# A change to a kernel

A Trainium2 kernel in raw Bass for eight cores. Each change is traced through the code before it is run; then its result is given, and at the end why.

## The inputs

From the reference program:

~~~python
D_MODEL = 1024
BATCH = 1
SEQ = 512
DEPTH = 1
CHUNK = 64
Q_BLOCK = 128
DSA_WIDTH = D_MODEL // 2
DSA_HEAD_DIM = 64
DSA_HEADS = DSA_WIDTH // DSA_HEAD_DIM
IDX_HEADS = 8
IDX_DIM = 64
TOPK_MAX = 256
HG_WIDTH = D_MODEL - DSA_WIDTH
HG_DK = 128
HG_HEADS = HG_WIDTH // HG_DK
HG_DV = HG_WIDTH // HG_HEADS
D_FF = ((8 * D_MODEL // 3 + 255) // 256) * 256
ALPHA = (2.0 * DEPTH) ** 0.25
BETA = (8.0 * DEPTH) ** -0.25
LN_EPS = 1e-5
RMS_EPS = 1e-6
SPLIT_SIZES = (DSA_WIDTH, DSA_WIDTH, DSA_WIDTH, IDX_HEADS * IDX_DIM, IDX_DIM, IDX_HEADS,
               HG_HEADS * HG_DK, HG_HEADS * HG_DK, HG_WIDTH, HG_WIDTH)
D_PROJ = sum(SPLIT_SIZES)
kernel_name = "hybrid_dsa_hgrn2_deepnorm_block"
_drawn_inputs = setup_inputs
def setup_inputs(seed: int = 0) -> dict:
    key = jax.random.key(seed)
    keys = jax.random.split(key, 16)
    f32 = jnp.float32
    x = jax.random.normal(keys[0], (BATCH, SEQ, D_MODEL), f32)
    col_scale = []
    for j, s in enumerate(SPLIT_SIZES):
        col_scale.append(jnp.full((s,), BETA if j in (2, 8) else 1.0, f32))
    col_scale = jnp.concatenate(col_scale)
    w_in = jax.random.normal(keys[1], (DEPTH, D_MODEL, D_PROJ), f32) * (D_MODEL ** -0.5) * col_scale
    w_out = jax.random.normal(keys[2], (DEPTH, D_MODEL, D_MODEL), f32) * (D_MODEL ** -0.5) * BETA
    hg_lb_logits = 0.1 * jax.random.normal(keys[3], (DEPTH + 1, HG_HEADS * HG_DK), f32)
    hg_norm_g = 1.0 + 0.02 * jax.random.normal(keys[4], (DEPTH, HG_WIDTH), f32)
    ln1_g = 1.0 + 0.02 * jax.random.normal(keys[5], (DEPTH, D_MODEL), f32)
    ln1_b = 0.02 * jax.random.normal(keys[6], (DEPTH, D_MODEL), f32)
    w_gate = jax.random.normal(keys[7], (DEPTH, D_MODEL, D_FF), f32) * (D_MODEL ** -0.5) * BETA
    w_up = jax.random.normal(keys[8], (DEPTH, D_MODEL, D_FF), f32) * (D_MODEL ** -0.5) * BETA
    w_down = jax.random.normal(keys[9], (DEPTH, D_FF, D_MODEL), f32) * (D_FF ** -0.5) * BETA
    ln2_g = 1.0 + 0.02 * jax.random.normal(keys[10], (DEPTH, D_MODEL), f32)
    ln2_b = 0.02 * jax.random.normal(keys[11], (DEPTH, D_MODEL), f32)
    return {"x": x, "w_in": w_in, "w_out": w_out, "hg_lb_logits": hg_lb_logits,
            "hg_norm_g": hg_norm_g, "ln1_g": ln1_g, "ln1_b": ln1_b, "w_gate": w_gate,
            "w_up": w_up, "w_down": w_down, "ln2_g": ln2_g, "ln2_b": ln2_b}
def setup_inputs(seed=0):
    import zlib
    import numpy as np
    out = dict(_drawn_inputs(seed))
    spreads = {}
    factors = {'hg_lb_logits': 3.249,
     'hg_norm_g': 8.0,
     'ln1_g': 2.694,
     'ln1_b': 2.732,
     'ln2_g': 2.921,
     'ln2_b': 2.83}
    for name, (base, spread) in spreads.items():
        noise = np.random.default_rng([zlib.crc32(name.encode()), seed]).standard_normal(out[name].shape)
        drawn = base * np.exp(spread * noise) if base else spread * noise
        out[name] = __import__('jax').numpy.asarray(drawn.astype(out[name].dtype))
    for name, factor in factors.items():
        out[name] = (out[name] * factor).astype(out[name].dtype)
    return out
~~~

## The kernel

This version passes the check below. Parts that the changes do not touch are left out, as marked.

~~~python
from contextlib import ExitStack
import concourse.bass as bass
from concourse import mybir
F32 = mybir.dt.float32
F32R = mybir.dt.float32r
I32 = mybir.dt.int32
ALU = mybir.AluOpType
ACT = mybir.ActivationFunctionType
CORES = 8
P = 128
SEQ, D = 512, 1024
OWN = SEQ // CORES
PRIOR = SEQ - OWN
TILES = SEQ // P
KT = D // P
# ... lines 16 to 19 left out
CH = 64
# ... lines 21 to 23 left out
ALPHA = 2.0 ** 0.25
# ... lines 25 to 39 left out
SLABS = ([("in", "ik", 2048, 72)]
# ... lines 41 to 48 left out
NS = len(SLABS)
NDOWN = FT // 2
SPLIT = [n for n, s in enumerate(SLABS) if s[0] in ("in", "x")]
OWN_SLABS = [n for n, s in enumerate(SLABS) if s[0] == "own"]
VALUE0 = SLABS.index(("value", 3144, 0))
# ... lines 54 to 60 stand in the diff
USED = [n for n in range(OWN_SLABS[-1] + 1) if n != DK1] + [DK1] + list(range(OWN_SLABS[-1] + 1, NS))
FREED = [(s, None) for s in range(RING)]
for m in USED:
    FREED.append((FREED[m][0], m))
    if SLABS[m][:3] == ("in", "dk", 768):
        FREED += [(RING, DECAYED), (RING + 1, SCORED)]
    if SLABS[m][:3] == ("in", "dv", 0):
# ... lines 68 to 80 stand in the diff
    return 16 * sum(1 for m in range(n + 1) if slot_of(m) == slot_of(n))
UNITS = [(k, u, SLABS[n][1]) for k, n in enumerate(SPLIT) for u in range(2 if SLABS[n][3] == 256 else 1)]
# ... lines 83 to 90 stand in the diff
FIRST = [(0, 1), (1, 2), (2, 3), (3, 4), (4, 6), (6, 8)]
X_BY_DVE = 4
PIECE_OF = [i for i, (a, b) in enumerate(FIRST) for _ in range(a, b)]
X1T_BANK = (7, 4, 7, 4)
NORM_PIECES = ((0, 128), (128, 256), (256, 512))
AT_BANK = [2 * (h // 4) + h % 2 for h in range(HEADS)]
AT_HALF = [(0, 1, 1, 0)[h % 4] for h in range(HEADS)]
def slab_arrays(w_in, w_out, w_gate, w_up, w_down):
    import numpy as np
    rows = {"in": w_in[0].reshape(KT, P, -1), "out": w_out[0].reshape(KT, P, -1), "gate": w_gate[0].reshape(KT, P, -1),
            "up": w_up[0].reshape(KT, P, -1), "down": w_down[0].reshape(FT, P, -1)}
    made = {"in": [], "ik": [], "out": [], "ffn": [], "down": []}
    def beside(a, b):
        return np.stack([a, b], axis=1).transpose(2, 0, 1, 3).reshape(P, -1)
    for s in SLABS:
        if s[1] == "dv":
            made["in"].append(rows["in"][4 * s[2]:4 * s[2] + 4, :, 1024:1536].transpose(1, 0, 2).reshape(P, -1))
        elif s[0] == "in":
            w = rows["in"][:, :, s[2]:s[2] + s[3]]
            w = w.transpose(1, 0, 2)
            made["ik" if s[1] == "ik" else "in"].append(w.reshape(P, -1))
        elif s[0] == "value":
            made["in"].append(rows["in"][4 * s[2]:4 * s[2] + 4, :, s[1]:s[1] + 512].transpose(1, 0, 2).reshape(P, -1))
        elif s[0] == "own":
            two = rows["in"][2 * s[2]:2 * s[2] + 2]
            made["in"].append(beside(*(two[:, :, c:c + 512] for c in OWN_COLUMNS[s[1]])))
        elif s[0] == "out":
            two = rows["out"][OUT_TILES[2 * s[1]:2 * s[1] + 2]]
            made["out"].append(beside(two[:, :, 0:512], two[:, :, 512:D]))
        elif s[0] == "ffn":
            (c, w), n = CHUNKS[s[1]], ffn_tiles(s[1])
            tiles = FFN_TILES[n * s[2]:n * s[2] + n]
            made["ffn"].append(beside(rows["gate"][tiles][:, :, c:c + w], rows["up"][tiles][:, :, c:c + w]))
        elif s[0] == "down":
            two = rows["down"][2 * s[1]:2 * s[1] + 2]
            made["down"].append(beside(two[:, :, 0:512], two[:, :, 512:D]))
    return {name: np.ascontiguousarray(np.stack(v)) for name, v in made.items()}
def array_of(n):
    def name(m):
        kind = SLABS[m][0]
        return "ik" if SLABS[m][1] == "ik" else "in" if kind in ("own", "value") else kind
    return name(n), sum(1 for m in range(n) if name(m) == name(n))
def build(nc, first, absent, columns, params, slabs, out):
    with ExitStack() as ctx:
        def sem(name):
            return ctx.enter_context(nc.semaphore(name))
        top = [SCRATCH + 128]
        def at(name, shape, dt, offset):
            return nc.alloc_sbuf_tensor_at(name, shape, dt, offset=offset)
        def keep(name, shape, dt=F32):
            size = 4
            for s in shape[1:]:
                size *= s
            t = at(name, shape, dt, top[0])
            top[0] += (size + 31) // 32 * 32
            assert top[0] <= 229344, (name, top[0])
            return t
        ctx.enter_context(nc.sbuf_tensor("arena", [P, 56500], F32))
        ident = keep("ident", [P, P])
# ... lines 150 to 152 left out
        gone = keep("gone", [P, SEQ])
# ... lines 154 to 172 left out
        eps_rms = keep("eps_rms", [P, 1])
        warm = keep("warm", [P, 1])
        xT_at = top[0]
        xT_hi = keep("xT_hi", [P, KT, SEQ], F32R)
        xT_lo = keep("xT_lo", [P, KT, SEQ], F32R)
# ... lines 178 to 184 stand in the diff
        hf_hi = w_hi_flat.rearrange("p (k c) -> p k c", c=512)
        xo_at = top[0]
        xo = keep("xo", [P, KT, OWN])
        kk_at = top[0]
        kkT = keep("kkT", [P, HG, SEQ])
        G_at = top[0]
        GT = keep("GT", [P, HG, SEQ])
        yT_at = top[0]
        yT = keep("yT", [P, KT, HG * OWN])
        kT_at = top[0]
        kT = keep("kT", [P, PAIRS, SEQ])
        v_at = top[0]
        vN = keep("vN", [P, TILES, 512])
        bm_at = top[0]
# ... lines 199 to 210 left out
        AT_at = top[0]
        AT = keep("AT", [P, TILES, HG, OWN])
        AT_lo = at("AT_lo", [P, TILES, HG * OWN], F32R, AT_at)
        AT_hi = at("AT_hi", [P, TILES, HG * OWN], F32R, hq_at)
        o_rms = keep("o_rms", [P, 2])
        hgT = keep("hgT", [P, HG, OWN])
        aT = at("aT", [P, PAIRS, OWN], F32, own_q_at)
        first_raw = at("first_raw", [P, KT, 1024], F32, kk_at)
        hf_raw, x_raw = first_raw[:, :, 0:512], first_raw[:, :, 512:1024]
        hf_lo = at("hf_lo", [P, KT, 1024], F32R, kk_at)
# ... lines 221 to 227 stand in the diff
        pT = at("pT", [P, PAIRS, TILES, P], F32, xT_at)
        ik_lo = at("ik_lo", [P, SEQ], F32R, ik2_at)
        ik_hi = at("ik_hi", [P, SEQ], F32R, bm_at + 4096)
        iq_parts = at("iq_parts", [P, PAIRS, 2, OWN], F32R, bm_at + 6144)
        iq_hi = at("iq_hi", [P, PAIRS, OWN], F32R, score_at)
        own_n = at("own_n", [P, 512], F32, bm_at + 2048)
        x1 = at("x1", [P, 512], F32, ik2_at)
        o_n = at("o_n", [P, 2, P], F32, score_at)
# ... lines 236 to 253 stand in the diff
            sem(s) for s in ("const_step", "ident_ready", "ident_r_ready", "consts_ready"))
        xT_hi_done, xT_lo_done, xo_ready = (sem(s) for s in ("xT_hi_done", "xT_lo_done", "xo_ready"))
        unit_done, dv_done, unit_out = sem("unit_done"), sem("dv_done"), sem("unit_out")
        own_copied, own_ps, own_out = sem("own_copied"), sem("own_ps"), sem("own_out")
        iw_ready, iw_summed, ik_ready = sem("iw_ready"), sem("iw_summed"), sem("ik_ready")
        ik_hi_done, ik_lo_done, iq_step = sem("ik_hi_done"), sem("ik_lo_done"), sem("iq_step")
        idx_done, rel_done, acc_done, acc_shifted = (sem(s) for s in ("idx_done", "rel_done", "acc_done", "acc_shifted"))
        topk_step, mask_ready, mask_spread, bias_ready = (
            sem(s) for s in ("topk_step", "mask_ready", "mask_spread", "bias_ready"))
        lb_step, lb_exp = sem("lb_step"), sem("lb_exp")
        f_done, kk_done, ln_done, G_done = sem("f_done"), sem("kk_done"), sem("ln_done"), sem("G_done")
        suffix, own_kept, R_done, R_exp, kd_mul = (sem(s) for s in ("suffix", "own_kept", "R_done", "R_exp", "kd_mul"))
        prior_ps, prior_out = sem("prior_ps"), sem("prior_out")
        lev_sub, lev_exp, lev_mul, lev_ps, A_step = (
            sem(s) for s in ("lev_sub", "lev_exp", "lev_mul", "lev_ps", "A_step"))
        qg_exp, qg_mul = sem("qg_exp"), sem("qg_mul")
        A_hi_done, A_lo_done = sem("A_hi_done"), sem("A_lo_done")
        sq_done, rms_root, rms_done, o_normed, o_turned = (
            sem(s) for s in ("sq_done", "rms_root", "rms_done", "o_normed", "o_turned"))
        ln_root = sem("ln_root")
        hg_scaled, r_step = sem("hg_scaled"), sem("r_step")
        qk_done, masked, exp_done, rinv_done, normed = (
            sem(s) for s in ("qk_done", "masked", "exp_done", "rinv_done", "normed"))
        pT_done, pT_dve, pT_out, pv_done, aT_out = sem("pT_done"), sem("pT_dve"), sem("pT_out"), sem("pv_done"), sem("aT_out")
        sums_open, seeded, sum_half, ln_step, ln_norm = (sem(s) for s in ("sums_open", "seeded", "sum_half", "ln_step", "ln_norm"))
        stats_done, stats_spread = sem("stats_done"), sem("stats_spread")
        x1T_ps, x1T_act, x1T_dve, x1_step = sem("x1T_ps"), sem("x1T_act"), sem("x1T_dve"), sem("x1_step")
        silu_done, h_done, hT_out = (sem(s) for s in ("silu_done", "h_done", "hT_out"))
        last_step, stored, end_loaded = sem("last_step"), sem("stored"), sem("end_loaded")
        block = ctx.enter_context(nc.Block())
        def raw(n):
            s = slot_of(n)
            return ring[s][:] if s < RING else more[s - RING][:]
        def wait_slab(eng, n):
            eng.wait_ge(slab_loaded[slot_of(n)], loaded(n))
# ... lines 289 to 300 left out
        def ik_raw(n):
            return raw(n)[:, 0:KT * 72].rearrange("p (k c) -> p k c", c=72)[:, :, 0:DH]
# ... lines 303 to 305 left out
        def unit_bank(j):
# ... lines 307 to 309 left out
            if kind in ("dv", "y"):
                return {"dv": DV_BANK, "y": Y_BANK}[kind][OF_KIND[kind].index(j)]
# ... lines 312 to 318 left out
        def _(sp):
            def load(n):
                before = FREED[n][1]
# ... lines 322 to 334 left out
                if n == NS - 1:
                    sp.dma_start(raw(n)[:, 0:size // 2], slabs[name][row][:, 0:size // 2]).then_inc(slab_loaded[slot_of(n)], 16)
                    sp.dma_start(raw(n)[:, size // 2:size], slabs[name][row][:, size // 2:size]).then_inc(end_loaded, 16)
                else:
                    sp.dma_start(raw(n)[:, 0:size], slabs[name][row]).then_inc(slab_loaded[slot_of(n)], 16)
            for i, (a, b) in enumerate(FIRST):
                rows = first[a * P:b * P, :].rearrange("(p r) c -> p r c", r=b - a)
                sp.dma_start(first_raw[:, a:b, :], rows).then_inc(first_loaded[i], 16)
            sp.dma_start(small_t[:], columns).then_inc(small_loaded, 16)
            for n in range(OWN_SLABS[KT // 2]):
                load(n)
            sp.dma_start(gone[0:OWN, :], absent.partition_broadcast(OWN).rearrange("p a s -> p (a s)")
                         ).then_inc(gone_loaded, 16)
# ... lines 348 to 350 left out
            sp.dma_start(out[:, 0:256], x1[:, 0:256]).then_inc(stored, 16)
            sp.wait_ge(stored, 32)
        @block.tensor
        def _(pe):
            mm, turn = nc.tensor.matmul, nc.tensor.transpose
            def three(o, a_hi, a_lo, b_hi, b_lo, first, end):
                mm(o, a_hi, b_hi, start=first, stop=False)
                mm(o, a_hi, b_lo, start=False, stop=False)
                return mm(o, a_lo, b_hi, start=False, stop=end)
            def keep_warm(count):
# ... lines 361 to 372 stand in the diff
                s = slot_of(SPLIT[k])
                pe.wait_ge(lo_done, k + 1)
                if kind == "dk":
                    pe.wait_ge(hf_out, HG)
# ... lines 377 to 381 left out
                if kind == "y":
                    pe.wait_ge(A_lo_done, 1)
                    for part in range(2):
                        for i in range(TILES):
                            c = slice(i * 512 + (2 * u + part) * P, i * 512 + (2 * u + part + 1) * P)
                            last = three(ps[:, unit_bank(j), 256 * part:256 * part + 256], hi[:, c], lo[:, c],
                                         AT_hi[:, i, :], AT_lo[:, i, :], i == 0, i == TILES - 1)
                elif kind == "ik":
                    for kt in range(KT):
                        both = ik_w[:, kt * P:(kt + 1) * P]
                        mm(ps[:, IK_BANK, :], both, xT_hi[:, kt, :], start=kt == 0, stop=False)
                        last = mm(ps[:, IK_BANK, :], both, xT_lo[:, kt, :], start=False, stop=kt == KT - 1)
                else:
                    for kt in tiles:
                        c = slice((2 * kt + u) * P, (2 * kt + u + 1) * P)
# ... lines 397 to 400 left out
            def value_products(kts):
                for kt in kts:
                    k = UNITS[OF_KIND["dv"][2 * (kt // 4)]][0]
                    pe.wait_ge(lo_done, k + 1)
                    c = slice(kt % 4 * 512, kt % 4 * 512 + 512)
                    for i in range(TILES):
# ... lines 407 to 415 left out
                        if kt == KT - 1 and i < TILES - 1:
# ... lines 417 to 419 left out
            def first_units():
                for kt in range(KT):
                    c = [slice(512 * kt + P * h, 512 * kt + P * (h + 1)) for h in range(HG)]
                    pe.wait_ge(first_hi, PIECE_OF[kt] + 1)
                    wait_x_hi(pe, kt)
                    if kt < KT - 1:
                        for h in range(HG):
                            mm(ps[:, h, :], w_hi_flat[:, c[h]], xT_hi[:, kt, :], start=kt == 0, stop=False)
                    pe.wait_ge(first_lo, PIECE_OF[kt] + 1)
                    pe.wait_ge(xT_lo_done, kt + 1)
                    for h in range(HG):
                        if kt == KT - 1:
                            mm(ps[:, h, :], w_hi_flat[:, c[h]], xT_hi[:, kt, :], start=False, stop=False)
                        mm(ps[:, h, :], hf_lo[:, kt, P * h:P * (h + 1)], xT_hi[:, kt, :], start=False, stop=False)
                        last = mm(ps[:, h, :], w_hi_flat[:, c[h]], xT_lo[:, kt, :], start=False, stop=kt == KT - 1)
                        if kt == KT - 1:
                            last.then_inc(hf_done, 1)
            def index_weights():
                wait_slab(pe, SPLIT[0])
                pe.wait_ge(xo_ready, 1)
                for kt in range(KT):
                    half = kt % 2
# ... lines 442 to 444 left out
            def beside(o_bank, n, cols, rows, first, end, fresh=()):
                wait_slab(pe, n)
                for kk, stationary in enumerate(rows):
                    if fresh and fresh[kk] % 4 < 2:
                        pe.wait_ge(x1T_act, (0, 1, 4, 5).index(fresh[kk]) + 1)
                    elif fresh:
                        pe.wait_ge(x1T_dve, (2, 3, 6, 7).index(fresh[kk]) + 1)
# ... lines 452 to 478 left out
            def index():
                pe.wait_ge(iq_step, 5)
                pe.wait_ge(ik_lo_done, 1)
                pe.wait_ge(iw_ready, 1)
                for g in range(PAIRS):
                    two = iq_parts[:, g, :, :]
                    mm(ps[:, 4 + g, :], two, ik_hi[:], start=True, stop=False)
                    mm(ps[:, 4 + g, :], two, ik_lo[:], start=False, stop=True).then_inc(idx_done, 1)
# ... lines 487 to 498 left out
            def levels():
# ... lines 500 to 504 left out
                for pair in range(NL // 2):
                    bank, c = level_home(2 * pair)
# ... lines 507 to 514 left out
            def values():
# ... lines 516 to 518 left out
                for g in range(2):
                    for kt in range(KT):
                        if g == 0 and kt % 2 == 0:
                            pe.wait_ge(unit_out, OF_KIND["y"][kt // 2] + 1)
                        for h in (2 * g, 2 * g + 1):
                            b, c = OWN * (h % 2), kt % 4 * 512 + h * P
                            last = mm(ps[b:b + OWN, 6, g * P:(g + 1) * P], yT[:, kt, h * OWN:(h + 1) * OWN],
                                      raw(VALUE0 + kt // 4)[:, c:c + P], start=kt == 0, stop=kt == KT - 1)
                        if g == 1 and kt % 4 == 3:
                            last.then_inc(slab_used, 1)
            def turn_values():
                pe.wait_ge(o_normed, 2)
                for g in range(2):
                    last = turn(ps[:, 6, 256 + g * P:256 + (g + 1) * P], o_n[:, g, :], ident[:])
# ... lines 533 to 540 left out
            def turn_p(g):
                pe.wait_ge(normed, g + 1)
                for j in range(TILES):
                    last = turn(ps[:, 2 + g % 2, j * P:(j + 1) * P], probs[:, g, j * P:(j + 1) * P], ident[:])
                last.then_inc(pT_done, 1)
            def weighted_values(g):
# ... lines 547 to 550 left out
                bank = 4 if g < 2 else 7
                pe.wait_ge(masked, 1 if g < 2 else PAIRS)
                pe.wait_ge(unit_out, OF_KIND["dv"][3] + 1)
                for j in range(TILES):
                    for h in (2 * g, 2 * g + 1):
                        b, q = OWN * (h % 2), OWN * AT_HALF[h]
                        last = mm(ps[b:b + OWN, bank, (g % 2) * OWN:(g % 2 + 1) * OWN], vN[:, j, h * DH:(h + 1) * DH],
                                  pT[:, AT_BANK[h], j, q:q + OWN], start=(j == 0), stop=(j == TILES - 1))
                last.then_inc(pv_done, 1)
            def open_sums(s):
# ... lines 561 to 564 left out
                for part in range(2):
                    one = ident_r[:]
                    mm(ps[:, SUM_BANK[s][part], 0:256].rearrange("p (a b) -> p a b", b=P), one,
                       one.unsqueeze(1).broadcast_to([P, 2, P]), start=True, stop=False).then_inc(sums_open, 1)
            def sums(s, n, rows, end):
                wait_slab(pe, n)
                steps = [(part, kk) for part in range(2) for kk in range(len(rows))]
                if n == NS - 1:
                    steps = [(part, kk) for kk in range(len(rows)) for part in range(2)]
                for part, kk in steps:
                    if n == NS - 1 and (part, kk) == (0, 1):
                        pe.wait_ge(end_loaded, 16)
                    for half in range(2):
                        a = (2 * kk + half) * 512 + 256 * part
                        last = mm(ps[OWN * half:OWN * (half + 1), SUM_BANK[s][part], 0:256], rows[kk], raw(n)[:, a:a + 256],
                                  start=False, stop=end and kk == len(rows) - 1)
                    if end and part == 0 and kk == len(rows) - 1:
                        last.then_inc(sum_half, 1)
                last.then_inc(slab_used, 1)
            def mix(i):
                if i == 0:
                    pe.wait_ge(seeded, 1)
                    pe.wait_ge(masked, PAIRS)
                if i < 2:
                    pe.wait_ge(aT_out, i + 1)
                else:
# ... lines 591 to 601 stand in the diff
            unit(dk[0])
            own_turned(0)
            unit(dk[1])
            index()
            own_products(1)
# ... lines 607 to 623 left out
            weighted_values(1)
            weighted_values(2)
            weighted_values(3)
            mix(0)
            turn_values()
# ... lines 629 to 639 stand in the diff
                if c >= 2:
                    pe.wait_ge(h_done, c - 1)
# ... lines 642 to 648 stand in the diff
            for c in range(len(CHUNKS)):
                ffn(c)
            for q in range(NDOWN):
                if q == 0:
                    pe.wait_ge(seeded, 2)
# ... lines 654 to 656 left out
        def _(act):
            def cp(o, i, scale=1.0):
                return nc.scalar.activation(o, i, ACT.Copy, scale=scale)
            def split_hi(k):
                n = SPLIT[k]
                wait_slab(act, n)
                if k >= 3:
                    wait_used(act, SPLIT[k - 2])
                elif k:
                    act.wait_ge(hf_done, HG)
                if SLABS[n][1] == "ik":
# ... lines 668 to 684 stand in the diff
                    cp(xT_hi[:, kt, :], x_raw[:, kt, :]).then_inc(xT_hi_done, 1)
# ... lines 686 to 691 stand in the diff
                if kind == "dv" and g < TILES - 1:
                    act.wait_ge(dv_done, g + 1)
                else:
                    act.wait_ge(unit_done, j + 1)
                src = ps[:, unit_bank(j), :]
                if kind == "ik":
                    cp(ik2[0:OWN, :], src[0:OWN, :])
                    cp(half_sum[0:OWN, :], src[OWN:P, :]).then_inc(unit_out, 1)
                elif kind == "dk":
                    cp(kT[:, g, :], src).then_inc(unit_out, 1)
                elif kind == "dv":
                    if g == 0:
                        act.wait_ge(mask_ready, 1)
                    cp(vN[:, g, :], src).then_inc(unit_out, 1)
                else:
                    cp(yT[:, 2 * g:2 * g + 2, :], src.rearrange("p (i f) -> p i f", i=2)).then_inc(unit_out, 1)
            def own_copy(p):
# ... lines 709 to 711 left out
                cp(own_n[:], ps[:, 2, :]).then_inc(own_copied, 1)
            def turned_of(which):
                return ps[:, 3, :].rearrange("p (g k q) -> p g k q", k=2, q=OWN)[:, :, which % 2, :]
            def to_heads(p, scale):
# ... lines 716 to 718 left out
                cp(own_q[:], turned_of(p), scale).then_inc(own_out, 1)
            def load_table(function):
                nc.scalar.activation(warm[:], eps_ln[:], function)
            def seed():
                act.wait_ge(sums_open, 4)
                act.wait_ge(x1_step, 2)
                for part in range(2):
                    last = cp(ps[:, SUM_BANK[1][part], 0:256], x1[:, 256 * part:256 * (part + 1)], ALPHA)
# ... lines 727 to 731 left out
            def turned_p(g):
                act.wait_ge(pT_done, g - 1)
                cp(pT[:, g, :, :].rearrange("p j q -> p (j q)"), ps[:, 2 + g % 2, :]).then_inc(pT_out, 1)
# ... lines 735 to 740 left out
            for half in range(2):
                for odd in range(2):
                    last = cp(iw_parts[OWN * half:OWN * (half + 1), odd, :],
                              ps[OWN * odd:OWN * (odd + 1), IW_BANK, half:8:2], IDX_SCALE)
# ... lines 745 to 747 left out
            cp(ik_hi[:], ik2[:]).then_inc(ik_hi_done, 1)
# ... lines 749 to 754 left out
            cp(hqT[:], turned_of(HQ)).then_inc(own_out, 1)
# ... lines 756 to 763 left out
            cp(half_sum[0:OWN, :], acc[OWN:P, :]).then_inc(acc_shifted, 1)
# ... lines 765 to 776 left out
            split_hi(4)
            act.wait_ge(prior_ps, 1)
            cp(AT[:, 0:2, :, :].rearrange("p i h t -> p (i h t)"), ps[:, 4, :])
            cp(AT[:, 2, :, :].rearrange("p h t -> p (h t)"), ps[:, 5, 0:256])
            cp(AT[0:OWN, 3, :, :].rearrange("p h t -> p (h t)"), ps[0:OWN, 5, 256:512]).then_inc(prior_out, 1)
# ... lines 782 to 788 stand in the diff
            exps(1)
            exps(2)
            exps(3)
            split_hi(6)
            for i in range(TILES):
# ... lines 794 to 799 stand in the diff
            turned_p(3)
            wait_used(act, VALUE0 + 1)
            for g in range(2):
                last = nc.scalar.activation(o_sq[:, g, :], ps[:, 6, g * P:(g + 1) * P], ACT.Square,
                                            accum_out=o_rms[:, g:g + 1])
# ... lines 805 to 807 left out
            for part in range(2):
                act.wait_ge(pv_done, 2 * part + 2)
                cp(aT[:, 2 * part:2 * part + 2, :].rearrange("p g q -> p (g q)"), ps[:, (4, 7)[part], 0:128]
                   ).then_inc(aT_out, 1)
            def root(s):
                act.wait_ge(ln_step, 2 * s + 1)
                nc.scalar.activation(rstd[:, s:s + 1], moments[:, s, 1:2], ACT.Sqrt, bias=eps_ln[:, 0:1]
                                     ).then_inc(ln_root, 1)
# ... lines 816 to 829 stand in the diff
                if c >= 2:
                    act.wait_ge(h_done, c - 1)
                nc.scalar.activation(silu_n[OWN:P, c % 2, 0:w], ps[0:OWN, c % 2, 0:w], ACT.Silu).then_inc(silu_done, 1)
            for c in range(len(CHUNKS)):
# ... lines 834 to 840 left out
            act.dma_start(out[:, 256:512], x1[:, 256:512]).then_inc(stored, 16)
        @block.vector
        def _(dve):
            V = nc.vector
            def split_lo(k):
                n = SPLIT[k]
                dve.wait_ge(hi_done, k + 1)
                if SLABS[n][1] == "ik":
                    hi, lo = ik_parts(ik_w[:])
                    V.tensor_tensor(lo, ik_raw(n), hi.bitcast(F32), ALU.subtract).then_inc(lo_done, 1)
                    return
                V.tensor_tensor(ring_lo[slot_of(n)][:], raw(n), w_hi[:, k % 2, :].bitcast(F32), ALU.subtract
# ... lines 853 to 855 left out
            V.tensor_copy(ident_r[:], ident[:]).then_inc(ident_r_ready, 1)
# ... lines 857 to 859 left out
            for i, (a, b) in enumerate(FIRST):
# ... lines 861 to 864 left out
                V.tensor_tensor(hf_lo[:, a:b, 0:512], hf_raw[:, a:b, :], hf_hi[:, a:b, :].bitcast(F32), ALU.subtract
                                ).then_inc(first_lo, 1)
                for kt in range(a, b):
                    wait_x_hi(dve, kt)
                    V.tensor_tensor(xT_lo[:, kt, :], x_raw[:, kt, :], xT_hi[:, kt, :].bitcast(F32), ALU.subtract
                                    ).then_inc(xT_lo_done, 1)
            split_lo(0)
            dve.wait_ge(small_loaded, 16)
            V.tensor_tensor(lb_m[:], lb_l[:, 0, :], lb_l[:, 1, :], ALU.max).then_inc(lb_step, 1)
            dve.wait_ge(lb_step, 1)
            V.tensor_tensor(lb_e[:], lb_l, lb_m[:].unsqueeze(1).broadcast_to([P, 2, HG]), ALU.subtract).then_inc(lb_step, 1)
            dve.wait_ge(lb_exp, 1)
            V.tensor_tensor(lb_m[:], lb_e[:, 0, :], lb_e[:, 1, :], ALU.add).then_inc(lb_step, 1)
# ... lines 878 to 882 left out
            V.tensor_scalar(one_lb[:], lb[:], -1.0, 1.0, ALU.mult, ALU.add).then_inc(lb_step, 1)
            dve.wait_ge(unit_out, OF_KIND["ik"][0] + 1)
            V.tensor_tensor(ik2[OWN:P, :], ik2[0:OWN, :], half_sum[0:OWN, :], ALU.add).then_inc(ik_ready, 1)
            dve.wait_ge(ik_ready, 1)
            V.tensor_tensor(ik2[0:OWN, :], ik2[0:OWN, :], half_sum[0:OWN, :], ALU.add).then_inc(ik_ready, 1)
            split_lo(1)
            dve.wait_ge(ik_hi_done, 1)
            V.tensor_tensor(ik_lo[:], ik2[:], ik_hi[:].bitcast(F32), ALU.subtract).then_inc(ik_lo_done, 1)
            G4 = GT[:].rearrange("p h (c t) -> p h c t", t=CH)
            for h in range(HG):
                dve.wait_ge(ln_done, h + 1)
                dve.wait_ge(consts_ready, 1)
                V.tensor_tensor_scan(out=GT[:, h, :], data0=keep_state[:], data1=GT[:, h, :], initial=0.0,
                                     op0=ALU.mult, op1=ALU.add).then_inc(G_done, 1)
# ... lines 897 to 900 left out
            for t, c in enumerate(reversed(range(PRIOR_CHUNKS))):
                if t == 0:
                    ins = V.tensor_copy(chunk_sum[:, :, c], G4[:, :, c, CH - 1])
                else:
                    dve.wait_ge(suffix, t)
                    ins = V.tensor_tensor(chunk_sum[:, :, c], chunk_sum[:, :, c + 1], G4[:, :, c, CH - 1], ALU.add)
                ins.then_inc(suffix, 1)
# ... lines 908 to 911 left out
            for odd in range(2):
                rows = slice(OWN * odd, OWN * (odd + 1))
                V.tensor_copy(iq_parts[0:OWN, :, odd, :], iq_hi[rows, :, :]).then_inc(iq_step, 1)
# ... lines 915 to 918 left out
            V.tensor_tensor(iw2[:], iw_parts[:, 0, :], iw_parts[:, 1, :], ALU.add).then_inc(iw_summed, 1)
            dve.wait_ge(iw_summed, 1)
            for g in range(PAIRS):
                dve.wait_ge(rel_done, g + 1)
                if g == 0:
                    ins = V.tensor_scalar(acc[:], rel[:, 0, :], iw2[:, 0:1], None, ALU.mult)
                else:
                    dve.wait_ge(acc_done, g)
                    ins = V.scalar_tensor_tensor(out=acc[:], in0=rel[:, g % 2, :], scalar=iw2[:, g:g + 1], in1=acc[:],
                                                 op0=ALU.mult, op1=ALU.add)
                ins.then_inc(acc_done, 1)
            dve.wait_ge(acc_shifted, 1)
            dve.wait_ge(consts_ready, 1)
            V.tensor_tensor(score[0:OWN, :], acc[0:OWN, :], half_sum[0:OWN, :], ALU.add).then_inc(topk_step, 1)
            dve.wait_ge(topk_step, 1)
            dve.wait_ge(gone_loaded, 16)
            V.scalar_tensor_tensor(out=score[0:OWN, :], in0=gone[0:OWN, :], scalar=NEG, in1=score[0:OWN, :],
                                   op0=ALU.mult, op1=ALU.add).then_inc(topk_step, 1)
            dve.wait_ge(topk_step, 2)
            V.tensor_scalar(gone[0:OWN, :], gone[0:OWN, :], FAR, None, ALU.mult).then_inc(mask_ready, 1)
            def spread_levels():
# ... lines 940 to 943 left out
                for l, m in enumerate(LEVELS):
                    bank, c = level_home(l)
                    rows = slice(OWN * (l % 2), OWN * (l % 2) + OWN)
# ... lines 947 to 978 left out
            V.tensor_tensor(gone[0:OWN, :], score[0:OWN, :], gone[0:OWN, :], ALU.add).then_inc(mask_ready, 1)
            split_lo(5)
            dve.wait_ge(mask_spread, 1)
            for g in range(PAIRS):
                V.scalar_tensor_tensor(out=probs[:, g, :], in0=dist[:], scalar=neg_slope[:, g:g + 1], in1=gone[:],
                                       op0=ALU.mult, op1=ALU.add).then_inc(bias_ready, 1)
            for g in range(PAIRS):
                dve.wait_ge(qk_done, g // 2 + 1)
                dve.wait_ge(bias_ready, 2 + g)
                V.tensor_tensor_reduce(out=probs[:, g, :], in0=ps[:, 4 + g, :], in1=probs[:, g, :], scale=-1.0,
                                       scalar=3.0e38, op0=ALU.add, op1=ALU.min, accum_out=nmax[:, g:g + 1]
# ... lines 990 to 996 left out
            for g in range(2):
                dve.wait_ge(normed, g + 1)
                for h in range(4):
                    rows = probs[32 * h:32 * (h + 1), g, :].rearrange("p (j q r) -> p q j r", q=4, r=32)
                    for q in range(4):
                        V.transpose(pT[32 * q:32 * (q + 1), g, :, 32 * h:32 * (h + 1)], rows[:, q, :, :]).then_inc(pT_dve, 1)
            dve.wait_ge(sums_open, 2)
            for part in range(2):
                ins = V.tensor_scalar(ps[:, SUM_BANK[0][part], 0:256], x1[:, 256 * part:256 * (part + 1)], ALPHA, None, ALU.mult)
            ins.then_inc(seeded, 1)
# ... lines 1007 to 1016 left out
            def moments_of(s):
                for half in range(2):
                    if half:
# ... lines 1020 to 1022 left out
                    V.bn_stats(out=stats[:, s, half, :], in_=ps[:, SUM_BANK[s][half], 0:256]).then_inc(stats_done, 1)
                dve.wait_ge(stats_done, 2 * s + 2)
                V.tensor_copy(stats[OWN:P, s, 2:4, :], stats[0:OWN, s, 0:2, :]).then_inc(stats_spread, 1)
                dve.wait_ge(stats_spread, 2 * s + 2)
                V.bn_aggr(out=moments[:, s, :], in_=stats[:, s, :, :]).then_inc(ln_step, 1)
            def scale_of(s):
# ... lines 1029 to 1034 stand in the diff
                half = a // 256
                V.tensor_scalar(x1n[:, a:b], ps[:, SUM_BANK[0][half], a % 256:a % 256 + b - a], moments[:, 0, 0:1],
                                rstd[:, 0:1], ALU.subtract, ALU.mult).then_inc(ln_norm, 1)
            for kt in (2, 3, 6, 7):
                k = kt % 4
                dve.wait_ge(x1T_ps, k + 1)
                V.tensor_scalar(x1T[:, kt, :], ps[:, X1T_BANK[k], OWN * (kt // 4):OWN * (kt // 4 + 1)], g1_t[:, kt:kt + 1],
                                b1_t[:, kt:kt + 1], ALU.mult, ALU.add).then_inc(x1T_dve, 1)
# ... lines 1043 to 1055 left out
            dve.wait_ge(par_ready, 1)
            dve.wait_ge(ln_step, 3)
            def centred(half):
                cols = slice(256 * half, 256 * (half + 1))
                V.scalar_tensor_tensor(out=x1[:, cols], in0=ps[:, SUM_BANK[1][half], 0:256], scalar=moments[:, 1, 0:1],
                                       in1=g2[:, cols], op0=ALU.subtract, op1=ALU.mult).then_inc(last_step, 1)
# ... lines 1062 to 1064 left out
            for half in range(2):
                cols = slice(256 * half, 256 * (half + 1))
                dve.wait_ge(last_step, 1 + half)
                V.scalar_tensor_tensor(out=x1[:, cols], in0=x1[:, cols], scalar=rstd[:, 1:2], in1=b2[:, cols],
                                       op0=ALU.mult, op1=ALU.add).then_inc(last_step, 1)
        @block.gpsimd
        def _(pool):
            g = nc.gpsimd
            n = [0]
            def then(ins):
                n[0] += 1
                ins.then_inc(const_step, 1)
                pool.wait_ge(const_step, n[0])
            then(g.memset(ident[:], 0.0))
            g.affine_select(out=ident[:], in_=ident[:], compare_op=ALU.not_equal, fill=1.0, base=0,
# ... lines 1080 to 1091 left out
            g.tensor_tensor(xo[:], xT_hi[:, :, PRIOR:SEQ].bitcast(F32), xT_lo[:, :, PRIOR:SEQ].bitcast(F32), ALU.add
# ... lines 1093 to 1095 left out
            then(g.tensor_scalar(dist[OWN:P, :], dist[OWN:P, :], -float(OWN), None, ALU.add))
            then(g.tensor_scalar(score[:], dist[:], 0.0, None, ALU.max))
            then(g.tensor_scalar(dist[:], dist[:], -1.0, 0.0, ALU.mult, ALU.max))
            g.tensor_tensor(dist[:], dist[:], score[:], ALU.add).then_inc(consts_ready, 1)
            pool.wait_ge(lb_step, 6)
            for h in range(HG):
                pool.wait_ge(hf_out, h + 1)
                g.tensor_scalar(GT[:, h, :], kkT[:, h, :], one_lb[:, h:h + 1], lb[:, h:h + 1], ALU.mult, ALU.add
                                ).then_inc(f_done, 1)
                pool.wait_ge(f_done, h + 1)
                g.tensor_scalar(kkT[:, h, :], GT[:, h, :], -1.0, 1.0, ALU.mult, ALU.add).then_inc(kk_done, 1)
# ... lines 1107 to 1109 left out
            for h in range(HG):
                g.tensor_tensor(G4[:, h, 0:PRIOR_CHUNKS, :],
                                chunk_sum[:, h, :].unsqueeze(2).broadcast_to([P, PRIOR_CHUNKS, CH]),
                                G4[:, h, 0:PRIOR_CHUNKS, :], ALU.subtract).then_inc(R_done, 1)
            pool.wait_ge(lo_done, 4)
            for l, m in enumerate(LEVELS):
                G1, G2 = blocks(G_own[:], m)
                e1, e2 = blocks(E[:, l, :, :], m)
                ref = G1[:, :, m - 1:m].broadcast_to([P, HG * CH // (2 * m), m])
                g.tensor_tensor(e1, ref, G1, ALU.subtract).then_inc(lev_sub, 1)
                g.tensor_tensor(e2, G2, ref, ALU.subtract).then_inc(lev_sub, 1)
# ... lines 1121 to 1132 left out
            pool.wait_ge(small_loaded, 16)
# ... lines 1134 to 1136 left out
            pool.wait_ge(par_ready, 1)
            pool.wait_ge(ln_norm, len(NORM_PIECES))
            g.tensor_tensor(x1[:], x1n[:], g1, ALU.mult).then_inc(x1_step, 1)
            pool.wait_ge(x1_step, 1)
            g.tensor_tensor(x1[:], x1[:], b1, ALU.add).then_inc(x1_step, 1)
def kernel(x, w_in, w_out, hg_lb_logits, hg_norm_g, ln1_g, ln1_b, w_gate, w_up, w_down, ln2_g, ln2_b):
    import numpy as np
    from concourse import bacc
    from concourse.bass_utils import run_bass_kernel_spmd
# ... lines 1146 to 1152 stand in the diff
    for c in range(CORES):
        empty = PRIOR - OWN * c
        context = np.concatenate([np.zeros((empty, D), tokens.dtype), tokens[0:OWN * (c + 1)]], axis=0)
        absent = np.zeros((1, SEQ), np.float32)
        absent[0, 0:empty] = 1.0
        both = np.concatenate([hf, context.reshape(SEQ, KT, P).transpose(2, 1, 0)], axis=2)
        first = np.concatenate([both[:, a:b].reshape(-1, 1024) for a, b in FIRST], axis=0)
        halves = context.reshape(TILES, P, 2, 512).transpose(2, 1, 0, 3).reshape(2, P, TILES * 512)
        cores.append({"in_w_x": np.ascontiguousarray(halves), "in_first": first, "in_absent": absent, **shared})
    nc = bacc.Bacc("TRN2", target_bir_lowering=False, num_devices=1, dynamic_dma_scratch_size=SCRATCH)
    given = {k: nc.dram_tensor(k, v.shape, mybir.dt.from_np(v.dtype), kind="ExternalInput").ap()
             for k, v in cores[0].items()}
    out = nc.dram_tensor("out_y", (P, 512), F32, kind="ExternalOutput").ap()
    build(nc, *(given[f"in_{k}"] for k in ("first", "absent", "columns", "params")),
          {k[5:]: v for k, v in given.items() if k.startswith("in_w_")}, out)
    results = run_bass_kernel_spmd(nc, cores, core_ids=list(range(CORES))).results
    return np.concatenate([np.concatenate([r["out_y"][0:OWN], r["out_y"][OWN:P]], axis=1) for r in results], axis=0)[None]
~~~

## The check

Each version is built for the chip and then run in the instruction-level simulator with its race detector on. The run must end, and the outputs must be finite and agree with the reference within bounds. A version can fail by a data race, a semaphore race, a deadlock, NaN or inf, wrong values, a read of memory that it has not written, or a refusal by the build. The simulator fills memory that was never written with NaN and refuses most reads of bytes that still belong to an earlier tile.

## Change 1, to the kernel above

~~~diff
--- before.py
+++ after.py
@@ -54,7 +54,7 @@
 OUT0 = SLABS.index(("out", 0))
 DOWN0 = SLABS.index(("down", 0))
 FFN_SLABS = [[n for n, s in enumerate(SLABS) if s[:2] == ("ffn", c)] for c in range(len(CHUNKS))]
-RING = 12
+RING = 13
 SCRATCH = 1024
 DECAYED, SCORED, LOGITS, TURNED = "decayed", "scored", "logits", "turned"
 DK1 = SLABS.index(("in", "dk", 768, 256))
@@ -68,13 +68,11 @@
         FREED.append((RING + 2, LOGITS))
     if SLABS[m][:3] == ("in", "dv", 1):
         FREED += [(RING + 3 + i, m) for i in range(3)]
-    if SLABS[m][:3] == ("x", "y", 0):
-        FREED.append((RING + 9, m))
     if SLABS[m][:3] == ("x", "y", 1):
         FREED.append((RING + 6, m))
     if m == VALUE0 + 1:
         FREED += [(RING + 7, m), (RING + 8, TURNED)]
-PLACES = RING + 10
+PLACES = RING + 9
 def slot_of(n):
     return FREED[n][0]
 def loaded(n):
@@ -83,8 +81,8 @@
 OF_KIND = {kind: [j for j, v in enumerate(UNITS) if v[2] == kind] for _, _, kind in UNITS}
 NU = len(UNITS)
 IK_BANK, IW_BANK = 4, 5
-ROWS_BANK = 4
-WARM = 5
+LOW_ROWS = 32
+ROWS_HOME = ([(6, 0, 0, 512)], [(4, 256, 0, 256), (7, 256, 256, 512)], [(2, 256, 0, 256), (3, 256, 256, 512)], [(0, 0, 0, 512)])
 DV_BANK = (1, 2, 3, 0)
 Y_BANK = (4, 7, 4, 7)
 SUM_BANK = ((5, 1), (2, 3))
@@ -178,7 +176,6 @@
         raw_at = top[0]
         ring = [keep(f"ring{i}", [P, 2048]) for i in range(RING)]
         ring_lo = [at(f"ring_lo{i}", [P, 2048], F32R, raw_at + 8192 * i) for i in range(RING)]
-        norms = keep("norms", [P, 4, 512])
         w_hi_at = top[0]
         w_hi = keep("w_hi", [P, 2, 2048], F32R)
         w_hi_flat = w_hi[:].rearrange("p k c -> p (k c)")
@@ -221,7 +218,9 @@
         keep_state = at("keep_state", [P, SEQ], F32, bm_at)
         rel = at("rel", [P, 2, SEQ], F32, v_at)
         acc = at("acc", [P, SEQ], F32, v_at + 4096)
-        rows_in = at("rows_in", [8, 512], F32, v_at + 4096)
+        rows_in = gone[0:LOW_ROWS + 8, :]
+        row_parts = at("row_parts", [LOW_ROWS + 8, 512], F32R, AT_at)
+        row_of = at("row_of", [LOW_ROWS + 8, 8, OWN], F32R, AT_at + 2048)
         half_sum = at("half_sum", [P, SEQ], F32, v_at + 6144)
         ik_w = at("ik_w", [P, KT * P], F32R, v_at)
         E = at("E", [P, NL, HG, OWN], F32, yT_at)
@@ -236,18 +235,19 @@
         o_sq = at("o_sq", [P, 2, P], F32, score_at + 1024)
         x1n = at("x1n", [P, 512], F32, hq_at)
         x1T = at("x1T", [P, KT, OWN], F32, xo_at)
+        norms = at("norms", [P, 4, 512], F32, w_hi_at + 8192)
         g1, b1, g2, b2 = (norms[:, i, :] for i in range(4))
         silu_n = at("silu_n", [P, 2, 512], F32, v_at)
         h_n = at("h_n", [P, 2, 512], F32, v_at + 4096)
         hT = at("hT", [P, FT, OWN], F32, xT_at)
         more = [at(f"more{i}", [P, 2048], F32, offset) for i, offset in enumerate(
-            [G_at, kk_at, kT_at] + [xT_at + 8192 * i for i in range(1, 4)] + [w_hi_at, yT_at, bm_at, w_hi_at + 8192])]
+            [G_at, kk_at, kT_at] + [xT_at + 8192 * i for i in range(1, 4)] + [w_hi_at, yT_at, bm_at])]
         ps = ctx.enter_context(nc.psum_tensor("ps", [P, 8, 512], F32))
         slab_loaded = [sem(f"slab_loaded{s}") for s in range(PLACES)]
         first_loaded = [sem(f"first_loaded{i}") for i in range(len(FIRST))]
         first_hi, first_lo, x_hi_dve = sem("first_hi"), sem("first_lo"), sem("x_hi_dve")
-        small_loaded, gone_loaded, par_loaded, rows_spread, par_ready = (
-            sem(s) for s in ("small_loaded", "gone_loaded", "par_loaded", "rows_spread", "par_ready"))
+        small_loaded, gone_loaded, par_loaded, rows_hi, rows_ready, rows_spread, par_ready = (
+            sem(s) for s in ("small_loaded", "gone_loaded", "par_loaded", "rows_hi", "rows_ready", "rows_spread", "par_ready"))
         hf_done, hf_out, iw_done = sem("hf_done"), sem("hf_out"), sem("iw_done")
         hi_done, lo_done, slab_used = sem("hi_done"), sem("lo_done"), sem("slab_used")
         const_step, ident_ready, ident_r_ready, consts_ready = (
@@ -361,12 +361,11 @@
                 for _ in range(count):
                     mm(ps[:, 3, 0:P], ident[:], ident[:], start=True, stop=True)
             def spread_rows():
-                pe.wait_ge(par_loaded, 16)
+                pe.wait_ge(rows_ready, 2)
                 for n in range(4):
-                    for half in range(2):
-                        r = 2 * n + half
-                        last = mm(ps[OWN * half:OWN * (half + 1), ROWS_BANK + n, :], ident[0:8, r:r + 1].broadcast_to([8, OWN]),
-                                  rows_in[:], start=True, stop=True)
+                    one = row_of[:, 2 * n:2 * n + 2, :].rearrange("p r t -> p (r t)")
+                    for bank, c, a, b in ROWS_HOME[n]:
+                        last = mm(ps[:, bank, c:c + b - a], one, row_parts[:, a:b], start=True, stop=True)
                     last.then_inc(rows_spread, 1)
             def unit(j, tiles=range(KT)):
                 k, u, kind = UNITS[j]
@@ -591,11 +590,9 @@
                     pe.wait_ge(r_step, 1)
                 sums(0, OUT0 + i, [(aT if i < 2 else hgT)[:, kt % 4, :] for kt in OUT_TILES[2 * i:2 * i + 2]], i == KT // 2 - 1)
             pe.wait_ge(ident_ready, 1)
-            keep_warm(WARM)
-            spread_rows()
+            keep_warm(11)
             dk, y = (OF_KIND[kind] for kind in ("dk", "y"))
             first_units()
-            pe.wait_ge(par_ready, 1)
             unit(OF_KIND["ik"][0])
             index_weights()
             own_products(0)
@@ -629,11 +626,14 @@
             mix(1)
             mix(2)
             mix(3)
-            keep_warm(WARM)
+            spread_rows()
+            keep_warm(2)
             open_sums(1)
             def turn_x1(blocks_of):
                 for k in blocks_of:
                     pe.wait_ge(ln_norm, min(k, 2) + 1)
+                    if k >= 2:
+                        pe.wait_ge(x1T_act, 4)
                     turn(ps[:, X1T_BANK[k], 0:P], x1n[:, k * P:(k + 1) * P], ident[:]).then_inc(x1T_ps, 1)
             turn_x1((0, 1))
             def ffn(c):
@@ -642,7 +642,7 @@
                 n, slabs_of = ffn_tiles(c), FFN_SLABS[c]
                 for i, m in enumerate(slabs_of):
                     tiles = FFN_TILES[n * i:n * i + n]
-                    if c == 0 and i == len(slabs_of) // 2:
+                    if c == 0 and i == 1:
                         turn_x1((2, 3))
                     beside(c % 2, m, CHUNKS[c][1], [x1T[:, kt, :] for kt in tiles], i == 0, i == len(slabs_of) - 1,
                            tiles if c == 0 else ())
@@ -668,17 +668,8 @@
                     ins = cp(ik_parts(ik_w[:])[0], ik_raw(n))
                 else:
                     ins = cp(w_hi[:, k % 2, :], raw(n))
-                if SLABS[n][0] == "x":
-                    half = SLABS[n][2]
-                    ins = cp(x1[OWN * half:OWN * (half + 1), :], raw(n)[OWN:P, (TILES - 1) * 512:TILES * 512])
                 ins.then_inc(hi_done, 1)
-            act.dma_start(rows_in[:], params).then_inc(par_loaded, 16)
             for i, (a, b) in enumerate(FIRST):
-                if i == 4:
-                    for n in range(4):
-                        act.wait_ge(rows_spread, n + 1)
-                        last = cp(norms[:, n, :], ps[:, ROWS_BANK + n, :])
-                    last.then_inc(par_ready, 1)
                 act.wait_ge(first_loaded[i], 16)
                 cp(hf_hi[:, a:b, :], hf_raw[:, a:b, :]).then_inc(first_hi, 1)
                 for kt in range(max(a, X_BY_DVE), b):
@@ -686,6 +677,15 @@
             split_hi(0)
             act.wait_ge(lb_step, 2)
             nc.scalar.activation(lb_e[:], lb_e[:], ACT.Exp).then_inc(lb_exp, 1)
+            def own_rows(half):
+                n = SLABS.index(("x", "y", half, 256))
+                wait_slab(act, n)
+                cp(x1[OWN * half:OWN * (half + 1), :], raw(n)[OWN:P, (TILES - 1) * 512:TILES * 512])
+            def rows_out(n):
+                act.wait_ge(rows_spread, n + 1)
+                for bank, c, a, b in ROWS_HOME[n]:
+                    last = cp(norms[:, n, a:b], ps[:, bank, c:c + b - a])
+                return last
             def out_of(j):
                 k, u, kind = UNITS[j]
                 g = OF_KIND[kind].index(j)
@@ -782,7 +782,9 @@
             act.wait_ge(prior_out, 1)
             act.wait_ge(A_step, 1 + NL)
             cp(AT_hi[:], AT[:].rearrange("p i h t -> p i (h t)")).then_inc(A_hi_done, 1)
+            own_rows(0)
             split_hi(5)
+            own_rows(1)
             act.wait_ge(mask_ready, 2)
             cp(gone[OWN:P, :], gone[0:OWN, :]).then_inc(mask_spread, 1)
             exps(0)
@@ -794,6 +796,7 @@
                 out_of(dv[i])
             out_of(y[0])
             load_table(ACT.Sqrt)
+            act.dma_start(rows_in, params).then_inc(par_loaded, 16)
             for i in range(1, 4):
                 out_of(y[i])
             turned_p(2)
@@ -816,14 +819,20 @@
             def spread_stats(s):
                 act.wait_ge(stats_done, 2 * s + 2)
                 cp(stats[0:OWN, s, 2:4, :], stats[OWN:P, s, 0:2, :]).then_inc(stats_spread, 1)
+            act.wait_ge(par_loaded, 16)
+            cp(row_parts[:], rows_in).then_inc(rows_hi, 1)
             spread_stats(0)
             root(0)
+            rows_out(3)
             for kt in (0, 1, 4, 5):
                 k = kt % 4
                 act.wait_ge(x1T_ps, k + 1)
                 nc.scalar.activation(x1T[:, kt, :], ps[:, X1T_BANK[k], OWN * (kt // 4):OWN * (kt // 4 + 1)], ACT.Identity,
                                      scale=g1_t[:, kt:kt + 1], bias=b1_t[:, kt:kt + 1]).then_inc(x1T_act, 1)
             load_table(ACT.Silu)
+            for n in range(3):
+                last = rows_out(n)
+            last.then_inc(par_ready, 1)
             def silu(c):
                 w = CHUNKS[c][1]
                 wait_used(act, FFN_SLABS[c][-1])
@@ -1029,6 +1038,13 @@
                 dve.wait_ge(ln_root, s + 1)
                 V.reciprocal(rstd[:, s:s + 1], rstd[:, s:s + 1]).then_inc(ln_step, 1)
                 dve.wait_ge(ln_step, 2 * s + 2)
+            V.tensor_tensor(row_of[:], ident[0:LOW_ROWS + 8, 0:8].unsqueeze(2).broadcast_to([LOW_ROWS + 8, 8, OWN]),
+                            ident[0:LOW_ROWS + 8, LOW_ROWS:LOW_ROWS + 8].unsqueeze(2).broadcast_to([LOW_ROWS + 8, 8, OWN]),
+                            ALU.add).then_inc(rows_ready, 1)
+            dve.wait_ge(rows_hi, 1)
+            low_rows = slice(LOW_ROWS, LOW_ROWS + 8)
+            V.tensor_tensor(row_parts[low_rows, :], rows_in[low_rows, :], row_parts[low_rows, :].bitcast(F32), ALU.subtract
+                            ).then_inc(rows_ready, 1)
             moments_of(0)
             scale_of(0)
             for a, b in NORM_PIECES:
@@ -1146,7 +1162,10 @@
     shared = {f"in_w_{k}": v for k, v in slab_arrays(*map(np.asarray, (w_in, w_out, w_gate, w_up, w_down))).items()}
     shared["in_columns"] = np.ascontiguousarray(np.concatenate(
         [np.asarray(v).reshape(-1, P) for v in (hg_lb_logits, hg_norm_g, ln1_g, ln1_b)], axis=0).T)
-    shared["in_params"] = np.concatenate([np.asarray(v).reshape(2, 512) for v in (ln1_g, ln1_b, ln2_g, ln2_b)], axis=0)
+    rows = np.concatenate([np.asarray(v).reshape(2, 512) for v in (ln1_g, ln1_b, ln2_g, ln2_b)], axis=0)
+    shared["in_params"] = np.zeros((LOW_ROWS + 8, 512), rows.dtype)
+    for a in (0, LOW_ROWS):
+        shared["in_params"][a:a + 8] = rows
     cores = []
     tokens = np.asarray(x)[0]
     hf = np.asarray(w_in)[0][:, 2632:3144].reshape(KT, P, 512).transpose(1, 0, 2)
~~~

### Trace

1. The diff, in order:
   - `RING` goes from 12 to 13. The `RING + 9` place, released at ("x","y",0), is dropped, and `PLACES` is `RING + 9`.
   - `ROWS_HOME` replaces `ROWS_BANK`: row pair 0 in bank 6, pair 1 in banks 4 and 7 columns 256:512, pair 2 in banks 2 and 3 columns 256:512, pair 3 in bank 0.
   - `norms` moves from its own space to `w_hi_at + 8192`.
   - `rows_in` becomes `gone[0:40]`. `row_parts` and `row_of` are placed over `AT`.
   - Semaphores `rows_hi` and `rows_ready` are added.
   - PE: `spread_rows` moves behind `mix(3)`, the early `par_ready` wait goes, and the second pair of x1 transposes moves to `i == 1` with a wait on `x1T_act`.
   - ACT: `own_rows`, `rows_out`, a later params DMA, and a copy to `row_parts`.
   - DVE: `row_of` and the low part.
   - Host: params become 40 rows.

2. Space. The added ring slab is 2048 × 4 = 8192 bytes. The removed `norms` is 4 × 512 × 4 = 8192 bytes. Net growth is zero. `PLACES` was 12 + 10 = 22 and is 13 + 9 = 22. Closed.

3. Can the ring starve? `FREED` gains one entry at the front and loses one at y0, so its length is unchanged. Entries before y0's old one shift one index later, so each load waits for the same release or an earlier one. Split slabs use `ring_lo[slot_of(n)]`, which needs a slot below `RING`; a larger ring does not hurt that. Closed by `slot_of` returning `FREED[n][0]`.

4. `norms` over `w_hi[:, 1]`. Its last split user is k = 5 (y0), since 5 % 2 = 1. PE reads it in the first two y units. ACT passes `out_of(y[i])` for i up to 3, which waits on `unit_done`, before any `rows_out`. Place `RING + 6` covers only `w_hi_at` to `w_hi_at + 8192`. Pool and DVE readers keep `wait_ge(par_ready, 1)`. Closed.

5. `own_rows`. `x1` shares `ik2_at` with `ik_lo`. The index matmuls are finished by then, because ACT has already made `half_sum` from `acc`, which DVE builds from `rel`. The read of y0 comes before `split_hi(5)` and the read of y1 before `split_hi(6)`. The in-place `split_lo` waits `hi_done`, raised by a later ACT instruction; the Trainium skill's page on PSUM calls ScalarE's queue strict FIFO. Closed.

6. `gone` reused by DMA. Its last readers are the four bias operations on DVE. The masking steps wait `bias_ready`, up to 2 + 3 = 5, and ACT has gone through the exps that follow masking before it issues `act.dma_start(rows_in, params)`. The ACT copy into `gone[OWN:P]` is covered by `mask_spread`, which DVE waited on earlier. The copy out waits `par_loaded` 16. Closed, as far as the printed lines show.

7. `row_parts` and `row_of` over `AT`: bytes 0:2048 and 2048:4096 of a 4096-byte tile. PE reads `AT_lo` in the y units. ACT writes `row_parts` behind `out_of(y[3])`. DVE writes `row_of` before `moments_of(0)`; the lines just above (1007 to 1016) are left out, so that ordering cannot be fully shown. No fault is claimed.

8. Values. `row_of` partition r < 8 is one at column r from the first ident slice, and partition 32 + r is one at column r from the second. Partitions 8 to 31 are zero in both slices. `row_parts` holds the rounded copy in 0:8 and the remainder in 32:40, with zeros between from `np.zeros`. Each output is hi + lo of row 2n for output partitions 0:64 and row 2n + 1 for 64:128. Both DVE inputs start in quadrant 0 for `row_of`, and in quadrant 1 for the remainder. Closed.

9. Waits. DVE raises `rows_ready` once at `row_of` and once after `rows_hi` 1; PE waits 2. ACT raises `rows_hi` without needing `mix(3)`. `moments_of(0)` comes after both increments on DVE. No cycle.

10. Banks when `spread_rows` runs. Banks 4 and 7 were read into `aT`, and `mix(1)` waited `aT_out` 2. Bank 6 is covered by `r_step` before `mix(2)`, as far as printed. Pair 3 in bank 0 is read by `rows_out(3)` ahead of the first `x1T_act` increment, which `ffn(0)` needs before writing bank 0. Closed for these.

11. Pair 2 in banks 2 and 3. `keep_warm(2)` and `open_sums(1)` write columns below 256. A start matmul clears bits, not data. ACT reaches `rows_out(2)` behind `x1T_ps` 2, raised after `open_sums(1)` in matmul order. The later sums wait for the seed, which ACT writes afterwards. Closed.

12. Pair 1 in banks 4 and 7. Does anything keep its read apart from the x1 transposes, given `X1T_BANK = (7, 4, 7, 4)`?
   - k = 0 and 1: PE writes bank 7, then bank 4. ACT waits `x1T_ps` 1 and 2 before reading, so `rows_out(1)` comes later. Closed.
   - k = 2 and 3: PE waits `ln_norm` 3 and `x1T_act` 4, then `turn(ps[:, X1T_BANK[k], 0:P], ...)` writes banks 7 and 4.
   - ACT, after raising `x1T_act` to 4, runs `load_table(ACT.Silu)`, `rows_out(0)` (bank 6), then `rows_out(1)`, reading `ps[:, 4, 256:512]` and `ps[:, 7, 256:512]`. Its only wait there is `rows_spread` 2, long met.
   - `par_ready` is raised after n = 2, and PE no longer waits on it.

   The two are therefore unordered: PE writes banks 7 and 4 while ACT may read the same banks on the same partitions. Columns are disjoint (0:128 against 256:512), so no data byte is shared. The Trainium skill's page on PSUM states that a different address in the same bank and quadrant still collides, and that PSUM must be guarded by bank.

13. DVE widens it. For kt = 2, 6, 3, 7 it reads banks 7 and 4 behind `x1T_ps` 3 and 4, and nothing orders that against `rows_out(1)` either. The same page counts reads against reads as collisions.

14. How near in time? From `x1T_act` 4, ACT spends a table load (about 1.3 µs) and a 512-column copy (about 0.6 µs) before bank 4. PE comes out of the first slab of `ffn(0)`, four fp32 products of 512 columns if that slab holds two tiles, possibly microseconds long. Overlap is plausible but not certain.

15. Does the wait on `x1T_act` 4 close it? It protects only the columns 0:128 that ACT reads for kt 0, 1, 4 and 5. It comes before `rows_out(1)` in ACT's order, so it does not cover that read. The suspicion stands.

16. Weighing. Space, ring, aliases, values and waits close where printed. What remains is PE's transposes k = 2 and 3 (and DVE's reads) against ACT's `rows_out(1)` in banks 7 and 4. It is certain as a missing order and only possible as an overlap in time. A detector that judges order by bank should report it; one that looks only at shared bytes or real overlap may let the version through. The forecast is a PSUM bank conflict, with moderate confidence.

Verdict before the run: it fails with a data race (chance of passing: 44 in 100).

### Result

The version failed with a data race.

~~~text
PsumBankConflict: PSUM bank conflict (core 0): PE WRITE(ps) and the earlier Activation READ(ps) both use PSUM bank 7, partitions 0-31, and nothing orders them: the earlier instruction is Activation instruction #91 and engine PE is only synchronized with Activation instructions through #87.
Prior Instruction I-1484 : ACT Activation out=[dt.float32@norms_143_set+768:[[2048, 128], [1, 256]]] in=[dt.float32@ps_set+3840:[[4096, 128], [1, 256]], 0, 1, 0] func=ActivationFunctionType.Copy 
Current Instruction I-1067 :  PE Matmult wait:S[x1T_act]>=4 out=[dt.float32@ps_set+3584:[[4096, 128], [1, 128]]] in=[dt.float32@ident_49_set:[[128, 128], [1, 128]], dt.float32@x1n_141_set+256:[[512, 128], [1, 128]]] start_tensor_calc=True stop_tensor_calc=True is_transpose=True tile_size=(128, 128) tile_position=(0, 0)  update:S[x1T_ps]++1
~~~

## Trying a fix

Step 12 found this fault. Activation #91 is the bank 7 copy of `rows_out(1)`; PE's transpose k = 2 waits `x1T_act` 4, which reaches only #87. The bank 7 and bank 4 reads can precede that increment, and follow `x1T_ps` 2.

~~~diff
--- before.py
+++ after.py
@@ -828,8 +828,10 @@
                 k = kt % 4
                 act.wait_ge(x1T_ps, k + 1)
+                if kt == 5:
+                    rows_out(1)
                 nc.scalar.activation(x1T[:, kt, :], ps[:, X1T_BANK[k], OWN * (kt // 4):OWN * (kt // 4 + 1)], ACT.Identity,
                                      scale=g1_t[:, kt:kt + 1], bias=b1_t[:, kt:kt + 1]).then_inc(x1T_act, 1)
             load_table(ACT.Silu)
-            for n in range(3):
+            for n in (0, 2):
                 last = rows_out(n)
             last.then_inc(par_ready, 1)
~~~

At kt = 5 ACT has waited `x1T_ps` 2, so both earlier transposes are done; its reads of banks 4 and 7 now precede `x1T_act` 4, which PE awaits before k = 2 and 3. DVE follows through `x1T_ps` 3 and 4, closing step 13 too. No count or space changes, `par_ready` still follows all four rows, and no cycle arises. A hidden later fault in the moved aliases or the feed-forward banks remains the main risk. Chance of passing: 85 in 100.

The patched version passed the check.

The run confirms that the bank 7 read now precedes `x1T_act` 4; the bank 4 read and DVE's waits follow the same order. The patched version was not run on a chip. The patch cures the fault and keeps the parked rows. The kt = 5 activation, and the PE work that needs it, now come after both copies of row pair 1. No other printed place needs mending.

## Why change 1 failed

The deciding rule is the Trainium skill's page on PSUM: TensorE and ScalarE collide in one bank and quadrant even at different columns, so the order must be by bank and quadrant, not by address. Before the change, ACT emptied the row banks and raised `par_ready` while the first weights were being loaded, and PE waited for it after `first_units()`, long before any x1 transpose.

On a chip the failing version lacks the order just as it does here. If the accesses overlap, the page gives `PSUM_COLLISION`, status 1004 and mostly wrong reads. Whether they overlap in time was not run.

The trace in hindsight. The forecast before the first run was right. Steps 12 and 15 decided it and hold, and step 13 holds too. The result settles step 16's doubt about the checker: a missing order is enough, without shared bytes. The message does not name the DVE reads of step 13; the patched version orders them as well, but no run tested them alone. Steps 5, 6, 7 and 10 leaned on lines left out.

To carry over. When a PSUM result is parked in unused columns of a bank, list every access to that bank, in the 32-partition quadrants that the result occupies, by an engine other than the one that reads it. Check that each is ordered before or after the parked result's read, and not only against the reads of its own columns. The write that parks the result needs the same check against the other engines.
